# Pacing of the expert-row gathers and gate scatters beside the gate-matrix phase

A Trainium2 kernel in raw Bass, reviewed for correctness before it was run.

## The reference

~~~python
import math
import jax, jax.numpy as jnp
from jax import lax
import numpy as np
D_MODEL = 1024
BATCH = 1
SEQ = 512
DEPTH = 1
D_MIX = D_MODEL
HEAD_DIM = 64
N_Q_HEADS = 8
N_KV_HEADS = 2
Q_PER_KV = N_Q_HEADS // N_KV_HEADS
D_ATTN = N_Q_HEADS * HEAD_DIM
D_CONV = D_MIX - D_ATTN
CONV_WIDTH = 31
WINDOW = 128
BLOCK = 128
N_BUCKETS = 32
MAX_EXACT = N_BUCKETS // 2
MAX_DISTANCE = 128
D_FF = int(math.ceil(8 * D_MODEL / 3 / 256) * 256)
EPS = 1e-6
D_Q = N_Q_HEADS * HEAD_DIM
D_KV = N_KV_HEADS * HEAD_DIM
D_IN = D_Q + 2 * D_KV + 2 * D_CONV
def rms_norm(x, g):
    xf = x.astype(jnp.float32)
    y = xf * lax.rsqrt(jnp.mean(xf * xf, axis=-1, keepdims=True) + EPS)
    return (y * g.astype(jnp.float32)).astype(x.dtype)
def layer_norm(x, g, b):
    xf = x.astype(jnp.float32)
    mu = jnp.mean(xf, axis=-1, keepdims=True)
    var = jnp.mean(jnp.square(xf - mu), axis=-1, keepdims=True)
    y = (xf - mu) * lax.rsqrt(var + EPS)
    return (y * g.astype(jnp.float32) + b.astype(jnp.float32)).astype(x.dtype)
def t5_causal_bucket(dist):
    is_small = dist < MAX_EXACT
    d = jnp.maximum(dist, 1).astype(jnp.float32)
    large = MAX_EXACT + (jnp.log(d / MAX_EXACT) / math.log(MAX_DISTANCE / MAX_EXACT)
                         * (N_BUCKETS - MAX_EXACT)).astype(jnp.int32)
    large = jnp.minimum(large, N_BUCKETS - 1)
    return jnp.where(is_small, dist, large)
def conformer_conv(u, conv_dw, conv_dw_b, conv_ln_g, conv_ln_b, w_conv_pw):
    a, gate = jnp.split(u, 2, axis=-1)
    h = a * jax.nn.sigmoid(gate)
    h = lax.conv_general_dilated(
        h, conv_dw[:, None, :].astype(h.dtype), window_strides=(1,),
        padding=[(CONV_WIDTH - 1, 0)],
        dimension_numbers=("NWC", "WIO", "NWC"),
        feature_group_count=D_CONV) + conv_dw_b
    h = jax.nn.silu(layer_norm(h, conv_ln_g, conv_ln_b))
    return h @ w_conv_pw
def sliding_window_attention(q, k, v, attn_sinks, rel_bias):
    B, S = q.shape[0], q.shape[1]
    nb = S // BLOCK
    qb = q.reshape(B, nb, BLOCK, N_KV_HEADS, Q_PER_KV, HEAD_DIM)
    pad = ((0, 0), (BLOCK, 0), (0, 0), (0, 0))
    kp, vp = jnp.pad(k, pad), jnp.pad(v, pad)
    def band(t):
        prev = t[:, :S].reshape(B, nb, BLOCK, N_KV_HEADS, HEAD_DIM)
        cur = t[:, BLOCK:].reshape(B, nb, BLOCK, N_KV_HEADS, HEAD_DIM)
        return jnp.concatenate([prev, cur], axis=2)
    kb, vb = band(kp), band(vp)
    scale = 1.0 / math.sqrt(HEAD_DIM)
    s = jnp.einsum("bnqhgd,bnkhd->bnhgqk", qb, kb).astype(jnp.float32) * scale
    qi = jnp.arange(BLOCK)[:, None]
    kj = jnp.arange(2 * BLOCK)[None, :]
    dist = qi + BLOCK - kj
    in_band = (dist >= 0) & (dist < WINDOW)
    bucket = t5_causal_bucket(jnp.maximum(dist, 0))
    bias = rel_bias.astype(jnp.float32)[bucket]
    bias = jnp.transpose(bias, (2, 0, 1)).reshape(N_KV_HEADS, Q_PER_KV, BLOCK, 2 * BLOCK)
    blk = jnp.arange(nb)[:, None, None]
    valid = in_band[None] & ((blk > 0) | (kj[None] >= BLOCK))
    s = jnp.where(valid[None, :, None, None], s + bias, -jnp.inf)
    sink = attn_sinks.astype(jnp.float32).reshape(N_KV_HEADS, Q_PER_KV, 1, 1)
    m = jnp.maximum(jnp.max(s, axis=-1, keepdims=True), sink)
    p = jnp.exp(s - m)
    denom = jnp.sum(p, axis=-1, keepdims=True) + jnp.exp(sink - m)
    p = (p / denom).astype(v.dtype)
    o = jnp.einsum("bnhgqk,bnkhd->bnqhgd", p, vb)
    return o.reshape(B, S, N_Q_HEADS * HEAD_DIM)
def first_inputs(seed: int = 0) -> dict:
    key = jax.random.key(seed)
    ks = jax.random.split(key, 20)
    f = jnp.float32
    nrm = lambda k, shp, sc: jax.random.normal(k, shp, f) * sc
    gain = lambda k, n: 1.0 + 0.05 * jax.random.normal(k, (n,), f)
    return {
        "x": jax.random.normal(ks[0], (BATCH, SEQ, D_MODEL), f),
        "mix_pre_g": gain(ks[1], D_MODEL),
        "mix_post_g": gain(ks[2], D_MODEL),
        "ffn_pre_g": gain(ks[3], D_MODEL),
        "ffn_post_g": gain(ks[4], D_MODEL),
        "w_in": nrm(ks[5], (D_MODEL, D_IN), D_MODEL ** -0.5),
        "conv_dw": nrm(ks[6], (CONV_WIDTH, D_CONV), CONV_WIDTH ** -0.5),
        "conv_dw_b": nrm(ks[7], (D_CONV,), 0.02),
        "conv_ln_g": gain(ks[8], D_CONV),
        "conv_ln_b": nrm(ks[9], (D_CONV,), 0.02),
        "w_conv_pw": nrm(ks[10], (D_CONV, D_CONV), D_CONV ** -0.5),
        "attn_sinks": nrm(ks[11], (N_Q_HEADS,), 0.5),
        "rel_bias": nrm(ks[12], (N_BUCKETS, N_Q_HEADS), 0.5),
        "w_out": nrm(ks[13], (D_MIX, D_MODEL), D_MIX ** -0.5),
        "w_gate": nrm(ks[14], (D_MODEL, D_FF), D_MODEL ** -0.5),
        "w_up": nrm(ks[15], (D_MODEL, D_FF), D_MODEL ** -0.5),
        "w_down": nrm(ks[16], (D_FF, D_MODEL), D_FF ** -0.5),
    }
def first_block(x, mix_pre_g, mix_post_g, ffn_pre_g, ffn_post_g, w_in, conv_dw, conv_dw_b,
              conv_ln_g, conv_ln_b, w_conv_pw, attn_sinks, rel_bias, w_out,
              w_gate, w_up, w_down):
    B, S, _ = x.shape
    h = x
    for _layer in range(DEPTH):
        hn = rms_norm(h, mix_pre_g)
        proj = hn @ w_in
        q = proj[..., :D_Q].reshape(B, S, N_Q_HEADS, HEAD_DIM)
        k = proj[..., D_Q:D_Q + D_KV].reshape(B, S, N_KV_HEADS, HEAD_DIM)
        v = proj[..., D_Q + D_KV:D_Q + 2 * D_KV].reshape(B, S, N_KV_HEADS, HEAD_DIM)
        u = proj[..., D_Q + 2 * D_KV:]
        attn_out = sliding_window_attention(q, k, v, attn_sinks, rel_bias)
        conv_out = conformer_conv(u, conv_dw, conv_dw_b, conv_ln_g, conv_ln_b, w_conv_pw)
        mixed = jnp.concatenate([attn_out, conv_out], axis=-1) @ w_out
        h = h + rms_norm(mixed, mix_post_g)
        hn = rms_norm(h, ffn_pre_g)
        ff = (jax.nn.silu(hn @ w_gate) * (hn @ w_up)) @ w_down
        h = h + rms_norm(ff, ffn_post_g)
    return h
A_GROUPS = 4
A_GROUP_DIM = 128
A_WIDTH = A_GROUPS * A_GROUP_DIM
CHUNK = 128
N_HEADS = 4
HEAD_DIM_2 = 128
B_WIDTH = N_HEADS * HEAD_DIM_2
KV_LATENT = 256
ROT_DIM = HEAD_DIM_2 // 4
IDX_HEADS = 4
IDX_DIM = 64
IDX_ROT = IDX_DIM // 4
TOPK_MAX = 256
Q_BLOCK = 128
ROPE_THETA = 500000.0
N_BRANCHES = 2
PEER_HEADS = 8
PEER_KEY_DIM = 256
PEER_HALF = PEER_KEY_DIM // 2
N_KEYS = 128
N_EXPERTS = N_KEYS * N_KEYS
PEER_TOPK = 16
PEER_BLOCK = 128
SPLITS = (A_WIDTH, A_WIDTH, B_WIDTH, KV_LATENT, IDX_HEADS * IDX_DIM, IDX_DIM, IDX_HEADS, N_BRANCHES * D_MODEL)
IN_WIDTH = sum(SPLITS)
SPLIT_OFFSETS = tuple(int(o) for o in np.cumsum(SPLITS)[:-1])
def rms_norm_2(x, g):
    xf = x.astype(jnp.float32)
    y = xf * lax.rsqrt(jnp.mean(xf * xf, axis=-1, keepdims=True) + EPS)
    return (y * g.astype(jnp.float32)).astype(x.dtype)
def layer_norm_2(x, g, b):
    xf = x.astype(jnp.float32)
    mu = jnp.mean(xf, axis=-1, keepdims=True)
    xc = xf - mu
    y = xc * lax.rsqrt(jnp.mean(xc * xc, axis=-1, keepdims=True) + EPS)
    return (y * g.astype(jnp.float32) + b.astype(jnp.float32)).astype(x.dtype)
def partial_rope(x, pos, rot_dim):
    half = rot_dim // 2
    inv = jnp.power(jnp.float32(ROPE_THETA), -jnp.arange(half, dtype=jnp.float32) * 2.0 / rot_dim)
    ang = pos.astype(jnp.float32)[..., None] * inv
    cos = jnp.cos(ang)[:, :, None, :]
    sin = jnp.sin(ang)[:, :, None, :]
    xr = x[..., :rot_dim].astype(jnp.float32)
    x1, x2 = xr[..., :half], xr[..., half:]
    rot = jnp.concatenate([x1 * cos - x2 * sin, x2 * cos + x1 * sin], axis=-1)
    return jnp.concatenate([rot.astype(x.dtype), x[..., rot_dim:]], axis=-1)
def chunked_spatial_gating(u, v, v_g, v_b, w_s, b_s):
    bsz, s, _ = u.shape
    u = jax.nn.gelu(u)
    v = layer_norm_2(jax.nn.gelu(v), v_g, v_b)
    v = v.reshape(bsz, s // CHUNK, CHUNK, A_GROUPS, A_GROUP_DIM)
    causal = jnp.tril(jnp.ones((CHUNK, CHUNK), dtype=bool))
    w = jnp.where(causal[None], w_s, jnp.zeros_like(w_s))
    z = jnp.einsum('gts,bcsgd->bctgd', w, v) + b_s.T[None, None, :, :, None]
    return u * z.reshape(bsz, s, A_WIDTH)
def dsa_attention(q, k, v, q_idx, k_idx, w_idx):
    bsz, s = q.shape[:2]
    n_sel = min(TOPK_MAX, s // 4)
    nblk = s // Q_BLOCK
    key_pos = jnp.arange(s)
    def to_blocks(a):
        return a.reshape(bsz, nblk, Q_BLOCK, *a.shape[2:]).swapaxes(0, 1)
    def gather_rows(table, idx):
        return table[idx]
    def block_fn(args):
        blk, qb, qib, wib = args
        q_pos = blk * Q_BLOCK + jnp.arange(Q_BLOCK)
        causal = key_pos[None, :] <= q_pos[:, None]
        logits = jnp.einsum('bqhd,bsd->bqhs', qib, k_idx, preferred_element_type=jnp.float32) * (IDX_DIM ** -0.5)
        scores = jnp.einsum('bqh,bqhs->bqs', wib.astype(jnp.float32), jax.nn.relu(logits))
        scores = jnp.where(causal[None], scores, -jnp.inf)
        _, idx = lax.top_k(scores, n_sel)
        valid = idx <= q_pos[None, :, None]
        k_sel = jax.vmap(gather_rows)(k, idx)
        v_sel = jax.vmap(gather_rows)(v, idx)
        att = jnp.einsum('bqhd,bqnd->bqhn', qb, k_sel, preferred_element_type=jnp.float32) * (HEAD_DIM_2 ** -0.5)
        att = jnp.where(valid[:, :, None, :], att, jnp.float32(-1e30))
        p = jax.nn.softmax(att, axis=-1).astype(v.dtype)
        return jnp.einsum('bqhn,bqnd->bqhd', p, v_sel)
    out = lax.map(block_fn, (jnp.arange(nblk), to_blocks(q), to_blocks(q_idx), to_blocks(w_idx)))
    return out.swapaxes(0, 1).reshape(bsz, s, B_WIDTH)
def peer(xn, wq, subkeys, u_tab, v_tab):
    bsz, s, d = xn.shape
    q = (xn @ wq).reshape(bsz, s, PEER_HEADS, 2, PEER_HALF)
    sub = jnp.einsum('bshpd,hpnd->bshpn', q, subkeys, preferred_element_type=jnp.float32)
    s_top, i_top = lax.top_k(sub, PEER_TOPK)
    cand = (s_top[..., 0, :, None] + s_top[..., 1, None, :]).reshape(bsz, s, PEER_HEADS, PEER_TOPK * PEER_TOPK)
    cand_idx = (i_top[..., 0, :, None] * N_KEYS + i_top[..., 1, None, :]).reshape(bsz, s, PEER_HEADS, PEER_TOPK * PEER_TOPK)
    best, pos = lax.top_k(cand, PEER_TOPK)
    expert = jnp.take_along_axis(cand_idx, pos, axis=-1)
    gate = jax.nn.softmax(best, axis=-1)
    nb = (bsz * s) // PEER_BLOCK
    hk = PEER_HEADS * PEER_TOPK
    xt = xn.reshape(nb, PEER_BLOCK, d)
    et = expert.reshape(nb, PEER_BLOCK, hk)
    gt = gate.reshape(nb, PEER_BLOCK, hk)
    def blk(args):
        xb, eb, gb = args
        ub = u_tab[eb]
        vb = v_tab[eb]
        a = jax.nn.gelu(jnp.einsum('td,ted->te', xb, ub, preferred_element_type=jnp.float32))
        return jnp.einsum('te,ted->td', (gb * a).astype(vb.dtype), vb)
    y = lax.map(blk, (xt, et, gt))
    return y.reshape(bsz, s, d)
def second_inputs(seed: int = 0) -> dict:
    key = jax.random.key(seed)
    ks = jax.random.split(key, 24)
    f32 = jnp.float32
    L = DEPTH
    nrm = lambda k, shape, scale: jax.random.normal(k, shape, f32) * scale
    x = jax.random.normal(ks[0], (BATCH, SEQ, D_MODEL), f32)
    positions = jnp.broadcast_to(jnp.arange(SEQ, dtype=jnp.int32)[None, :], (BATCH, SEQ))
    return {
        "x": x,
        "positions": positions,
        "norm1_g": 1.0 + nrm(ks[1], (L, D_MODEL), 0.02),
        "w_in": nrm(ks[2], (L, D_MODEL, IN_WIDTH), D_MODEL ** -0.5),
        "v_norm_g": 1.0 + nrm(ks[3], (L, A_WIDTH), 0.02),
        "v_norm_b": nrm(ks[4], (L, A_WIDTH), 0.02),
        "spatial_w": nrm(ks[5], (L, A_GROUPS, CHUNK, CHUNK), CHUNK ** -0.5),
        "spatial_b": 1.0 + nrm(ks[6], (L, A_GROUPS, CHUNK), 0.1),
        "kv_norm_g": 1.0 + nrm(ks[7], (L, KV_LATENT), 0.02),
        "w_uk": nrm(ks[8], (L, KV_LATENT, HEAD_DIM_2), KV_LATENT ** -0.5),
        "w_uv": nrm(ks[9], (L, KV_LATENT, HEAD_DIM_2), KV_LATENT ** -0.5),
        "q_norm_g": 1.0 + nrm(ks[10], (L, HEAD_DIM_2), 0.02),
        "k_norm_g": 1.0 + nrm(ks[11], (L, HEAD_DIM_2), 0.02),
        "w_a_out": nrm(ks[12], (L, A_WIDTH, D_MODEL), A_WIDTH ** -0.5),
        "w_b_out": nrm(ks[13], (L, B_WIDTH, D_MODEL), B_WIDTH ** -0.5),
        "w_o": nrm(ks[14], (L, D_MODEL, D_MODEL), D_MODEL ** -0.5),
        "norm2_g": 1.0 + nrm(ks[15], (L, D_MODEL), 0.02),
        "peer_wq": nrm(ks[16], (L, D_MODEL, PEER_HEADS * PEER_KEY_DIM), D_MODEL ** -0.5),
        "peer_subkeys": nrm(ks[17], (L, PEER_HEADS, 2, N_KEYS, PEER_HALF), PEER_HALF ** -0.5),
        "peer_u": nrm(ks[18], (L, N_EXPERTS, D_MODEL), D_MODEL ** -0.5),
        "peer_v": nrm(ks[19], (L, N_EXPERTS, D_MODEL), 0.5 * PEER_HEADS ** -0.5),
    }
def second_block(x, positions, norm1_g, w_in, v_norm_g, v_norm_b, spatial_w, spatial_b, kv_norm_g, w_uk, w_uv,
              q_norm_g, k_norm_g, w_a_out, w_b_out, w_o, norm2_g, peer_wq, peer_subkeys, peer_u, peer_v):
    bsz, s, d = x.shape
    h = x
    for l in range(DEPTH):
        xn = rms_norm_2(h, norm1_g[l])
        proj = xn @ w_in[l]
        u, v, q, c_kv, q_idx, k_idx, w_idx, gates = jnp.split(proj, SPLIT_OFFSETS, axis=-1)
        y_a = chunked_spatial_gating(u, v, v_norm_g[l], v_norm_b[l], spatial_w[l], spatial_b[l])
        c_n = rms_norm_2(c_kv, kv_norm_g[l])
        k = rms_norm_2(c_n @ w_uk[l], k_norm_g[l])
        vv = c_n @ w_uv[l]
        qh = rms_norm_2(q.reshape(bsz, s, N_HEADS, HEAD_DIM_2), q_norm_g[l])
        qh = partial_rope(qh, positions, ROT_DIM)
        k = partial_rope(k[:, :, None, :], positions, ROT_DIM)[:, :, 0, :]
        qi = partial_rope(q_idx.reshape(bsz, s, IDX_HEADS, IDX_DIM), positions, IDX_ROT)
        ki = partial_rope(k_idx[:, :, None, :], positions, IDX_ROT)[:, :, 0, :]
        wi = w_idx * (IDX_HEADS ** -0.5)
        y_b = dsa_attention(qh, k, vv, qi, ki, wi)
        g = jax.nn.sigmoid(gates.reshape(bsz, s, N_BRANCHES, d))
        merged = g[:, :, 0, :] * (y_a @ w_a_out[l]) + g[:, :, 1, :] * (y_b @ w_b_out[l])
        h = h + merged @ w_o[l]
        hn = rms_norm_2(h, norm2_g[l])
        h = h + peer(hn, peer_wq[l], peer_subkeys[l], peer_u[l], peer_v[l])
    return h
def setup_inputs(seed=0):
    out = dict(first_inputs(seed))
    for name, value in second_inputs(seed + 1).items():
        if name != "x":
            out[name + "_2"] = value
    return out
def reference(
    x, mix_pre_g, mix_post_g, ffn_pre_g, ffn_post_g, w_in, conv_dw, conv_dw_b, conv_ln_g,
    conv_ln_b, w_conv_pw, attn_sinks, rel_bias, w_out, w_gate, w_up, w_down, positions_2,
    norm1_g_2, w_in_2, v_norm_g_2, v_norm_b_2, spatial_w_2, spatial_b_2, kv_norm_g_2, w_uk_2,
    w_uv_2, q_norm_g_2, k_norm_g_2, w_a_out_2, w_b_out_2, w_o_2, norm2_g_2, peer_wq_2,
    peer_subkeys_2, peer_u_2, peer_v_2,
):
    x = first_block(
        x, mix_pre_g, mix_post_g, ffn_pre_g, ffn_post_g, w_in, conv_dw, conv_dw_b, conv_ln_g,
        conv_ln_b, w_conv_pw, attn_sinks, rel_bias, w_out, w_gate, w_up, w_down,
    )
    return second_block(
        x, positions_2, norm1_g_2, w_in_2, v_norm_g_2, v_norm_b_2, spatial_w_2, spatial_b_2,
        kv_norm_g_2, w_uk_2, w_uv_2, q_norm_g_2, k_norm_g_2, w_a_out_2, w_b_out_2, w_o_2,
        norm2_g_2, peer_wq_2, peer_subkeys_2, peer_u_2, peer_v_2,
    )
_drawn_inputs = setup_inputs
def setup_inputs(seed=0):
    import zlib
    import numpy as np
    out = dict(_drawn_inputs(seed))
    spreads = {}
    factors = {'conv_ln_b': 3.159,
     'attn_sinks': 7.174,
     'norm1_g_2': 5.615,
     'v_norm_g_2': 25.198,
     'v_norm_b_2': 24.584,
     'spatial_b_2': 2.785,
     'kv_norm_g_2': 8.0,
     'q_norm_g_2': 8.0,
     'k_norm_g_2': 8.0,
     'norm2_g_2': 56.396}
    for name, (base, spread) in spreads.items():
        noise = np.random.default_rng([zlib.crc32(name.encode()), seed]).standard_normal(out[name].shape)
        drawn = base * np.exp(spread * noise) if base else spread * noise
        out[name] = __import__('jax').numpy.asarray(drawn.astype(out[name].dtype))
    for name, factor in factors.items():
        out[name] = (out[name] * factor).astype(out[name].dtype)
    return out
~~~

## The kernel before

This version passed the check below.

Parts that the change does not touch are left out, as marked.

~~~python
import math
from contextlib import ExitStack
import numpy as np
import concourse.bass as bass
from concourse import mybir
F32 = mybir.dt.float32
F32R = mybir.dt.float32r
I32 = mybir.dt.int32
U32 = mybir.dt.uint32
ALU = mybir.AluOpType
ACT = mybir.ActivationFunctionType
AX_X = mybir.AxisListType.X
P = 128
T = 512
NT = T // P
D = 1024
KD = D // P
EPS = 1e-6
NEG = -1e30
TAKEN = -3e38
HD = 64
NH = 8
WIN = 128
BUCKETS = 32
TAPS = 31
CC = 4
FF = 2816
KF = FF // P
SKEW = 3 * P
GR = 4
TOPK = min(256, T // 4)
ROUND = float(1.5 * 2 ** 23)
TURN = [6.28125, 0.0019354820251464844, -1.7484556025237907e-07]
PI_BELOW = 3.1415925
NROT = 16 + 8
NEXP = 128
N_KEYS = 128
PH = 8
SEL = 16
WIDE, NARROW = 4, 4
NSUM = WIDE * SEL + (SEL - WIDE) * NARROW
HS = PH * SEL
TD = 384
NTD = TD // P
TOK4 = 4
NFOUR = TD // TOK4
TSCAT = P
FIRST_FOUR = TSCAT // TOK4
GTOK = 64
NGT = TD // GTOK
NGSTAY = 2
TSTAY = TD - NGSTAY * GTOK
NQ = 4
NAC = 3
NAG = 4
NGA = 3
UP_BY_PART = 1
UP_BEFORE_SEL = 16
UP_AFTER_SEL = 1
GATE_UPS = 86
FIRST_GATE_UP = 2 * PH * UP_BY_PART + UP_BEFORE_SEL + UP_AFTER_SEL
LAST_GATE_UP = FIRST_GATE_UP + GATE_UPS
NGATHER = 4
EARLY = 2
SCATTERS = [0, 2, 1, 2, 1, 2, 2, 1, 2, 1, 2]
ZRUN = 64
ZBLOCKS = 8
NKEPT = 6
SENT = NEXP - NKEPT
UP_ROWS_1, UP_ROWS_2 = 112, HS
EXPS_AFTER = FIRST_GATE_UP - 5
WARM = 28
LOAD_AT = NEXP - 2 * NAG
NR, NW = 3, 3
MERGE_ORDER = [("wa", 0), ("wa", 1), ("wb", 0), ("wb", 1), ("wa", 2), ("wb", 2), ("wa", 3), ("wb", 3)]
RING = 2
def fours_of(x):
    b = x - FIRST_GATE_UP
    if not 0 <= b < GATE_UPS:
        return range(0)
    fours = NFOUR - FIRST_FOUR
    return range(FIRST_FOUR + b * fours // GATE_UPS, FIRST_FOUR + (b + 1) * fours // GATE_UPS)
def rows_until(slot):
    ups = NEXP - FIRST_GATE_UP
    after = min(slot, GATE_UPS) + max(min(slot, ups) - GATE_UPS, 0)
    rest = 2 * HS - EARLY - ups
    return EARLY + after + min(max(slot - ups, 0) * rest // (NEXP - 4), rest)
def scattered_until(row):
    heads, part = divmod(row, len(SCATTERS))
    return min(heads * SEL + sum(SCATTERS[:part]), HS)
def slot_after_row(row):
    return next(n for n in range(3 * NEXP) if rows_until(n) > row)
def t5_bucket(dist):
    exact = BUCKETS // 2
    if dist < exact:
        return dist
    large = np.float32(np.log(np.float32(dist) / np.float32(exact))) / np.float32(math.log(WIN / exact))
    return min(exact + int(np.float32(large) * np.float32(BUCKETS - exact)), BUCKETS - 1)
def shape_constants():
    onehot = np.zeros((BUCKETS + 1, SKEW), np.float32)
    for m in range(SKEW):
        dist = 2 * P - 1 - m
        onehot[t5_bucket(dist) if 0 <= dist < WIN else BUCKETS, m] = 1.0
    inv = [np.power(np.float32(500000.0), -np.arange(n, dtype=np.float32) * np.float32(2.0) / np.float32(2 * n))
           for n in (16, 8)]
    return onehot, np.concatenate(inv).astype(np.float32).reshape(1, NROT)
def block_pair_kernel(nc, A, onehot_rows, inv_freq, out):
    ctx = ExitStack()
    with ctx:
        def sb(name, shape, dt=F32, scope=ctx):
            return scope.enter_context(nc.sbuf_tensor(name, shape, dt))
        sems = {}
        def s(name):
            if name not in sems:
                sems[name] = ctx.enter_context(nc.semaphore(name))
            return sems[name]
        banks = [ctx.enter_context(nc.psum_tensor(f"bank{b}", [P, 512], F32)) for b in range(8)]
        number = {}
        def bank_of(key):
            return banks[number[key] % 8]
        def wait_full(eng, key):
            n = number[key]
            eng.wait_ge(s(f"full{n % 8}"), n // 8 + 1)
            return banks[n % 8]
        def wait_read(eng, key):
            n = number[key]
            eng.wait_ge(s(f"free{n % 8}"), n // 8 + 1)
        def frees(key):
            return s(f"free{number[key] % 8}")
        units = []
        unit_at = {}
        def unit(key, k, n, parts):
            unit_at[key] = len(units)
            units.append((k, n, parts))
        def chunked(w):
            return w.rearrange("(k p) n -> p k n", p=P)
        win = A["w_in"]
        QT = NH * HD // P
        for c in range(CC):
            for name, first in (("cg", QT + 2 + CC), ("ca", QT + 2)):
                unit((name, c), KD, P, [(0, win[first + c])])
        unit(("kk", 0), KD, P, [(0, win[QT])])
        unit(("v", 0), KD, P, [(0, win[QT + 1])])
        for c in range(4):
            unit(("q", c), KD, P, [(0, win[c])])
        def rows_unit(name, w, h, i):
            unit((name, h, i), 2, 512, [(0, w[h][:, 2 * i:2 * i + 2, :])])
        for i in range(2):
            rows_unit("wo", A["w_out"], 0, i)
        for c in range(2):
            unit(("pw", c), CC, 2 * P, [(0, A["w_conv_pw"][c])])
        for i in range(2, 4):
            rows_unit("wo", A["w_out"], 0, i)
        for i in range(4):
            rows_unit("wo", A["w_out"], 1, i)
        for c in range(KF):
            unit(("wg", c), KD, P, [(0, A["w_gate"][c])])
            unit(("wu", c), KD, P, [(0, A["w_up"][c])])
        for h in range(2):
            for i in range(KF // 2):
                rows_unit("wd", A["w_down"], h, i)
        for n, name in ((2, "ci"), (1, "qn"), (0, "vn")):
            for j in range(4):
                unit((name, j), 2, 512, [(0, A["w_in_2_vqc"][n][:, 2 * j:2 * j + 2, :])])
            if name == "ci":
                unit(("kw", 0), KD, 68, [(0, A["w_in_2_kw"][0])])
                for c in range(4):
                    unit(("u2", c), KD, P, [(0, A["w_in_2_u"][c])])
        for c in range(16):
            unit(("gt", c), KD, P, [(0, A["w_in_2_gates"][c])])
        for name, c in MERGE_ORDER:
            unit((name, c), 4, 2 * P, [(0, A["w_a_out_2" if name == "wa" else "w_b_out_2"][c])])
        for h in range(2):
            for i in range(4):
                rows_unit("wo2", A["w_o_2"], h, i)
        for c in range(2):
            unit(("wq", c), KD, P, [(0, A["peer_wq_2"][c])])
        for c in range(2 * PH):
            if c >= 2:
                unit(("wq", c), KD, P, [(0, A["peer_wq_2"][c])])
            for x in range(c * UP_BY_PART, (c + 1) * UP_BY_PART):
                unit(("u", x), KD, P, [(0, A["peer_u_2"][x])])
        for x in range(2 * PH * UP_BY_PART, NEXP):
            unit(("u", x), KD, P, [(0, A["peer_u_2"][x])])
        for x in range(NEXP):
            unit(("e", x), 1, D, [(0, A["peer_v_2"][x])])
        def heads_of(i, per):
            first = (i % 2) * (NH // 2) + (i // 2) * per
            return slice(first, first + per)
        def half_of(h):
            at = h // (NH // 2) * HD
            return slice(at, at + HD)
        ident = sb("ident", [P, P])
        ones = sb("ones", [P, P])
        eps = sb("eps", [P, 1])
        vec = sb("vec", [P, 64])
        taps = sb("taps", [P, P])
        hN = sb("hN", [P, NT, D])
        rst = sb("rst", [P, 8, NT])
        unread = sb("unread", [P, 5])
        XH = sb("XH", [P, KD, T], F32R)
        with ExitStack() as under:
            o_sb = sb("o_sb", [P, NTD, D], F32, under)
        XL = sb("XL", [P, KD, T], F32R)
        with ExitStack() as under:
            ga = sb("ga", [P, 2, TD], F32, under)
            GH = sb("GH", [P, NGA, TD], F32R, under)
            GL = sb("GL", [P, NGA, TD], F32R, under)
        sq = sb("sq", [P, RING, T])
        rt = sb("rt", [P, T])
        with ExitStack() as under:
            scat_at = sb("scat_at", [P, HS], U32, under)
            scat_gate = sb("scat_gate", [P, HS], F32, under)
            scat_expert = sb("scat_expert", [P, HS], F32, under)
        rstd = sb("rstd", [P, T])
        xn = sb("xn", [P, RING, T])
        wraw = sb("wraw", [P, NR, 1024], F32)
        WH = sb("WH", [P, NW, 1024], F32R)
        WL = sb("WL", [P, NW, 1024], F32R)
        with ExitStack() as sc:
            aH = sb("aH", [P, 4, T], F32R, sc)
            aL = sb("aL", [P, 4, T], F32R, sc)
        y = sb("y", [P, KD, T], F32)
        iota128 = sb("iota128", [P, P], F32)
        own_row = sb("own_row", [P, 1], F32)
        VROWS = [("mix_pre", KD), ("ffn_pre", KD), ("norm1", KD), ("norm2", KD),
                 ("dw_b", CC), ("ln_g", CC), ("ln_b", CC)]
        vec_col, at = {}, 0
        for name, n in VROWS:
            vec_col[name] = at
            at += n
        NV = at
        def vcol(name, c):
            return vec[:, vec_col[name] + c:vec_col[name] + c + 1]
        with ExitStack() as sc:
            hpad = sb("hpad", [P, CC, TAPS - 1 + T], F32, sc)
            cacc = sb("cacc", [P, CC, T], F32, sc)
            sg = sb("sg", [P, 2, T], F32, sc)
            kk = sb("kk", [P, T], F32, sc)
            vT = sb("vT", [P, T], F32, sc)
            v1 = sb("v1", [P, NT, P], F32, sc)
            q1 = sb("q1", [P, 4, T], F32, sc)
            biasT = sb("biasT", [P, NH, 2 * P], F32, sc)
            sc1 = sb("sc1", [P, 2, NH, 2 * P], F32, sc)
            pT1 = sb("pT1", [P, NH, 2, P], F32, sc)
            sinkb = sb("sinkb", [P, NH], F32, sc)
            st1 = sb("st1", [P, 2, 8, NH], F32, sc)
            relb = sb("relb", [BUCKETS + 1, NH], F32, sc)
            relbB = sb("relbB", [BUCKETS + 1, NH, P], F32, sc)
            oneh = sb("oneh", [BUCKETS + 1, SKEW], F32, sc)
            cln = sb("cln", [P, 2, T], F32, sc)
        tap_diag = [tile[:, a, m * P:(m + 1) * P] for tile in (xn, cln) for a in range(2) for m in range(4)]
        diags_plan = [3, 3, 2, 2, 2, 2, 2, 8, 7]
        TAP_GROUPS = [(0, 8), (8, 16), (16, 24), (24, TAPS)]
        brow = sc1[:, :, :, :].rearrange("p a h n -> p (a h n)")[:, 0:NH * SKEW].rearrange("p (h n) -> p h n", h=NH)
        skew_dram = nc.dram_tensor("skew_rows", (P, NH, SKEW), F32).ap()
        with ExitStack() as sc:
            fH = sb("fH", [P, KF, T], F32R, sc)
            fL = sb("fL", [P, KF, T], F32R, sc)
        conv_out = fH[:, 9:21, :]
        with ExitStack() as sc:
            ug = sb("ug", [P, GR, T], F32, sc)
            gt = sb("gt", [P, 2 * KD, T], F32, sc)
            vga = sb("vga", [P, 4, T], F32, sc)
            vv = sb("vv", [P, NT, P], F32, sc)
            with ExitStack() as under:
                bH = sb("bH", [P, 4, T], F32R, under)
                sb("below_bL", [P, T], F32, under)
                bL = sb("bL", [P, 4, T], F32R, under)
            qkT = sb("qkT", [P, 5, T], F32, sc)
            qiT = sb("qiT", [P, 4, T], F32, sc)
            rl = sb("rl", [P, 2, T], F32, sc)
            pT2 = sb("pT2", [P, NT, 4, P], F32, sc)
            wT = sb("wT", [P, GR, P], F32, sc)
            wukv = sb("wukv", [P, 2, 2 * P], F32, sc)
            gkv = sb("gkv", [P, 2 * P], F32, sc)
            gqk = sb("gqk", [P, 2, P], F32, sc)
            causal = sb("causal", [P, P], F32, sc)
            ck = sb("ck", [P, NT, 2 * P], F32, sc)
            widx = sb("widx", [P, NT, 4], F32, sc)
            cosin = sb("cosin", [P, 2, NT, NROT], F32, sc)
            st2 = sb("st2", [P, 112], F32, sc)
            isc1 = sb("isc1", [P, 2 * P], F32, sc)
            posi = sb("posi", [P, NT], I32, sc)
            posf = sb("posf", [P, NT], F32, sc)
            invb = sb("invb", [P, NROT], F32, sc)
# ... lines 287 to 301 left out
        HALF = T // 2
# ... lines 303 to 317 left out
        ac = sb("ac", [P, NAC, TD], F32, late)
        gidx = sb("gidx", [P, HS], U32, late)
        ggate = sb("ggate", [P, HS], F32, late)
        gdot = sb("gdot", [P, HS], F32, late)
        x_nat = sb("x_nat", [P, D], F32, late)
        with ExitStack() as sc:
# ... lines 324 to 338 left out
            hot = sb("hot", [P, 2, 2 * NT, SEL, SEL], F32, sc)
            sel = sb("sel", [P, 3, NT, HS], F32, sc)
            bsum = sb("bsum", [P, NT * PH], F32, sc)
        ijcol, gcol = sq, rt
        iota16 = iota128[:, 0:SEL]
        gd = nc.dram_tensor("gate_matrices", (NEXP, P, TSTAY), F32).ap()
        ad = nc.dram_tensor("activations", (NEXP, P, TD), F32).ap()
# ... lines 346 to 358 left out
        LOW_BY_DVE = unit_at[("u", FIRST_GATE_UP)]
        NORM_LOWS = [1] + [unit_at[key] + j for key in (("wg", 0), ("ci", 0), ("wq", 0)) for j in (1, 2)]
        BESIDE_TAPS = range(unit_at[("cg", 2)], unit_at[("q", 3)] + 1)
        TAPS_PER_LOW = 6
# ... lines 363 to 373 left out
        def _(pe):
# ... lines 375 to 427 left out
            def by_halves(n, keys, between=None):
                outs = {}
                def part(i, half):
# ... lines 431 to 435 left out
                    for k in range(KD):
                        if k % 2 == 0:
                            wait_read(pe, ("xt", n, half, k // 2))
                        mm = split(outs[i][:, tok], wh[:, k, :], wl[:, k, :], XH[:, k, tok], XL[:, k, tok], k == 0,
                                   k == KD - 1, begins=k == 0 and half == min(i, 1))
                    if half == 1:
                        full(mm, *key)
# ... lines 443 to 505 left out
            def scores(b):
# ... lines 507 to 509 left out
                w = P if b == 0 else 2 * P
                k0 = max(b - 1, 0) * P
                per = 512 // w
                for i in range(NH // per):
# ... lines 514 to 845 left out
        def store(eng):
            eng.wait_ge(s("rows_used"), 2 * HS)
            eng.dma_start(out[0, TD:T, :], hN[:, NTD, :]).then_inc(s("stored"), 16)
            for t in range(NTD):
# ... lines 850 to 855 left out
        def _(sp):
# ... lines 857 to 947 left out
            for x in range(NEXP):
                stream(unit_at[("e", x)])
                end = min(x + NAG, NEXP)
                for n in range(loaded, end):
                    load_weighing(n)
# ... lines 953 to 955 left out
        def _(pool):
# ... lines 957 to 994 left out
            pool.wait_ge(s("index_made"), 1)
            for row in range(2 * HS):
                if row >= NGATHER:
                    pool.wait_ge(s("rows_used"), row - NGATHER + 1)
                pool.indirect_dma_start(out=gathered[:, row % NGATHER, :], out_offset=None,
                                        in_=(u_rows if row < HS else v_rows)[:, :],
                                        in_offset=bass.IndirectOffsetOnAxis(ap=gidx[:, row % HS:row % HS + 1], axis=0)
                                        ).then_inc(s(f"row_landed{row % NGATHER}"), 16)
                for k in range(scattered_until(row), scattered_until(row + 1)):
                    scatter(k)
                if scattered_until(row) == HS > scattered_until(row - 1):
                    pool.wait_ge(s("scattered"), 16 * HS)
                    for four in range(NFOUR - NQ, NFOUR):
                        wait_full(pool, ("gm", four))
# ... lines 1009 to 1013 left out
        def _(act):
            cast = [0]
            arrived = [0] * NR
            def cast_to(key_or_u, ahead=2):
                u1 = key_or_u if type(key_or_u) is int else unit_at[key_or_u] + ahead
                while cast[0] <= min(u1, len(units) - 1):
                    u = cast[0]
                    k, n, parts = units[u]
# ... lines 1022 to 1398 left out
            def copy_gates(four):
# ... lines 1400 to 1406 left out
                if at + TOK4 == GTOK and tt < NGT - NGSTAY:
                    for n in range(tt * per, (tt + 1) * per):
                        wait_read(act, ("gm", n))
                    act.dma_start(gd.rearrange("i j t -> j i t")[:, :, tt * GTOK:(tt + 1) * GTOK], Gs[:, tt % 2, :, :]).then_inc(s(f"g_out{tt}"), 16)
            def activate_rows(slot):
                for n, (first, end) in enumerate(((0, UP_ROWS_1), (UP_ROWS_1, UP_ROWS_2))):
                    if slot == slot_after_row(end - 1) + 2:
                        act.wait_ge(s("rows_used"), end)
                        act.activation(gdot[:, first:end], gdot[:, first:end], ACT.Gelu_apprx_tanh).then_inc(
# ... lines 1416 to 1442 left out
        def _(dve):
# ... lines 1444 to 1527 left out
            def convolution():
                def gated(c):
                    wait_read(dve, ("cg", c))
                    src = wait_full(dve, ("ca", c))
                    dve.tensor_tensor(hpad[:, c, TAPS - 1:], src[:, :], sg[:, c % 2, :], ALU.mult).then_inc(
                        frees(("ca", c)), 1)
                before, tapped, beside = {}, [0], iter(BESIDE_TAPS)
                def tap(c, w):
                    tapped[0] += 1
                    if tapped[0] % TAPS_PER_LOW == 0:
                        low(next(beside, len(units)), s("w_beside"))
                    if w == 0:
                        gated(c)
# ... lines 1541 to 1555 left out
                for c in range(CC - 2):
                    for w in range(alone, TAPS):
# ... lines 1558 to 1560 left out
                        if c == CC - 3 and w == alone:
                            gated(CC - 1)
                for u in beside:
                    low(u, s("w_beside"))
                return lambda w: tap(CC - 2, w), range(alone, TAPS)
            def attention(tap, taps_left):
                dve.wait_ge(s("bias_landed"), 16)
                dve.wait_ge(s("sinks_landed"), 16)
                def logits(b):
# ... lines 1570 to 1581 left out
                    wait_read(dve, ("sc", b, NH // per - 1))
                    link(dve.tensor_reduce(st[:, 0, :], sc1[:, b % 2, :, 0:w], AX_X, ALU.max))
                    link(dve.tensor_tensor(st[:, 0, :], st[:, 0, :], sinkb[:, :], ALU.max))
                    dve.tensor_scalar(st[:, 1, :], st[:, 0, :], -1.0, None, ALU.mult)
                    dve.tensor_tensor(st[:, 3, :], sinkb[:, :], st[:, 0, :], ALU.subtract).then_inc(s("sink_gap"), 1)
# ... lines 1587 to 1656 left out
            def angles():
# ... lines 1658 to 1664 left out
                for f in range(2):
# ... lines 1666 to 1670 left out
                    for part in TURN[1:]:
                        link(dve.scalar_tensor_tensor(out=r, in0=turns, scalar=-part, in1=r, op0=ALU.mult, op1=ALU.add))
                    link(dve.tensor_scalar(r, r, quarter * 2 * math.pi, PI_BELOW, ALU.add, ALU.min))
                    dve.tensor_scalar(r, r, -PI_BELOW, None, ALU.max).then_inc(s("angles"), 1)
            def rotate(x, half, at, heads, signal=None):
                x1, x2 = x[:, :, 0:heads, 0:half], x[:, :, 0:heads, half:2 * half]
# ... lines 1677 to 1714 left out
            def select(b, first=0, end=TOPK // 8):
                sc = isc[b]
                for _ in range(first, end):
                    link(dve.max(m8[:, :], sc))
                    link(dve.match_replace(out=sc, in_to_replace=m8[:, :], in_values=sc, imm_value=TAKEN))
                if end == TOPK // 8:
# ... lines 1721 to 1763 left out
            def sparse_logits(b):
# ... lines 1765 to 1778 left out
                for h in range(4):
                    wait_read(dve, ("at", b, h))
                link(dve.tensor_reduce(amax[b % 2], att[b], AX_X, ALU.max))
                dve.tensor_scalar(amax[b % 2], amax[b % 2], -1.0, None, ALU.mult).then_inc(s("amax"), 1)
            def sparse_probs(b):
# ... lines 1784 to 1850 left out
            def best16(src, work, values, indices, made, ranked):
                first, rest, second = {}, {}, {}
                for t in range(NT):
                    if made:
                        dve.wait_ge(s("dve_link"), made[t])
                    first[t] = step(dve.max(values(t, 0), src(t)))
                if ranked:
                    dve.wait_ge(s("ranked"), ranked)
                for t in range(NT):
                    dve.wait_ge(s("dve_link"), first[t])
                    dve.max_index(indices(t, 0), values(t, 0), src(t))
                    rest[t] = step(dve.match_replace(out=work(t), in_to_replace=values(t, 0), in_values=src(t),
                                                     imm_value=TAKEN))
                for t in range(NT):
                    dve.wait_ge(s("dve_link"), rest[t])
                    second[t] = step(dve.max(values(t, 1), work(t)))
                for t in range(NT):
                    dve.wait_ge(s("dve_link"), second[t])
                    last = dve.max_index(indices(t, 1), values(t, 1), work(t))
                last.then_inc(s("ranked"), 1)
            def choose_experts():
# ... lines 1872 to 1990 left out
                dve.scalar_tensor_tensor(out=scat_at[:, :], in0=scat_expert[:, :], scalar=float(TSTAY),
                                         in1=own_row[:, 0:1].to_broadcast([P, HS]), op0=ALU.mult, op1=ALU.add).then_inc(
                                             s("scatter_made"), 1)
            def low(u, made=s("w_low")):
# ... lines 1995 to 2002 left out
            def use_row(row):
                dve.wait_ge(s(f"row_landed{row % NGATHER}"), 16 * (row // NGATHER + 1))
                at = gathered[:, row % NGATHER, :]
                if row == 0:
                    dve.wait_ge(s("x_nat_made"), 1)
                if row == HS:
                    dve.wait_ge(s("gates_copied"), 1)
                if row < HS:
                    dve.tensor_tensor_reduce(out=at, in0=at, in1=x_nat[:, :], scale=1.0, scalar=0.0, op0=ALU.mult, op1=ALU.add,
                                             accum_out=gdot[:, row:row + 1]).then_inc(s("rows_used"), 1)
                    return
                for n, (first, end) in enumerate(((0, UP_ROWS_1), (UP_ROWS_1, UP_ROWS_2))):
                    if row - HS == first:
                        dve.wait_ge(s("rows_active"), n + 1)
                        link(dve.tensor_tensor(gdot[:, first:end], gdot[:, first:end], ggate[:, first:end], ALU.mult))
                dve.wait_ge(s("rows_used"), row)
                dve.scalar_tensor_tensor(out=hN[:, NTD, :], in0=at, scalar=gdot[:, row - HS:row - HS + 1],
                                         in1=hN[:, NTD, :], op0=ALU.mult, op1=ALU.add).then_inc(s("rows_used"), 1)
            def use_rows(slot):
                for row in range(rows_until(slot), rows_until(slot + 1)):
                    use_row(row)
            def gate_matrices():
# ... lines 2025 to 2040 left out
                low(LOW_BY_DVE + 1)
                for row in range(EARLY):
                    use_row(row)
                for x in range(FIRST_GATE_UP, NEXP):
# ... lines 2045 to 2096 left out
def kernel(**inputs):
# ... lines 2098 to 2139 left out
    for name, value in list(laid.items()) + [("onehot_rows", onehot), ("inv_freq", inv)]:
        a = _np.ascontiguousarray(value)
        arrays[f"in_{name}"] = a
        views[name] = nc.dram_tensor(f"in_{name}", a.shape, _mybir.dt.from_np(a.dtype), kind="ExternalInput").ap()
    out = nc.dram_tensor("out", (1, T, D), F32, kind="ExternalOutput").ap()
# ... lines 2145 to 2148 left out
~~~

## The change

The change lightens the Vector engine's load while it builds the gate matrices. Instead of one gathered expert row per up-projection slot it uses six rows in seven slots, and the rows put off are spread over the later weighing slots. The gate scatters are packed into nine gathers per head instead of eleven, so that all 128 are still issued before the gate-matrix phase ends. The totals of 256 rows and 128 scatters stay the same.

~~~diff
--- before.py
+++ after.py
@@ -61,9 +61,9 @@
 FIRST_GATE_UP = 2 * PH * UP_BY_PART + UP_BEFORE_SEL + UP_AFTER_SEL
 LAST_GATE_UP = FIRST_GATE_UP + GATE_UPS
 NGATHER = 4
 EARLY = 2
-SCATTERS = [0, 2, 1, 2, 1, 2, 2, 1, 2, 1, 2]
+SCATTERS = [1, 2, 2, 2, 1, 2, 2, 2, 2]
 ZRUN = 64
 ZBLOCKS = 8
 NKEPT = 6
 SENT = NEXP - NKEPT
@@ -81,10 +81,11 @@
     fours = NFOUR - FIRST_FOUR
     return range(FIRST_FOUR + b * fours // GATE_UPS, FIRST_FOUR + (b + 1) * fours // GATE_UPS)
 def rows_until(slot):
     ups = NEXP - FIRST_GATE_UP
-    after = min(slot, GATE_UPS) + max(min(slot, ups) - GATE_UPS, 0)
-    rest = 2 * HS - EARLY - ups
+    beside = GATE_UPS * 6 // 7
+    after = min(slot, GATE_UPS) * 6 // 7 + max(min(slot, ups) - GATE_UPS, 0)
+    rest = 2 * HS - EARLY - (beside + ups - GATE_UPS)
     return EARLY + after + min(max(slot - ups, 0) * rest // (NEXP - 4), rest)
 def scattered_until(row):
     heads, part = divmod(row, len(SCATTERS))
     return min(heads * SEL + sum(SCATTERS[:part]), HS)
~~~

## The check

The check is the build for the chip, then a run in the instruction-level simulator with its race detector on. The run must end, and the outputs must be finite and agree with the reference within bounds. The ways it can end:

A. it passes
B. a data race: two accesses to the same memory (SBUF, PSUM or DRAM) that nothing orders, a PSUM bank conflict among them
C. a semaphore race: a wait that different increments can meet, or an increment or clear that is not ordered with a wait and can change what the wait sees
D. deadlock or hang: instructions wait on each other for ever, whether the build finds the cycle, the simulator stops, or the run times out
E. NaN or inf turns up in an output or on the way
F. wrong values: finite, but they differ from the reference by more than the check allows
G. a read of memory that was never written or still holds another tile's data, or an access out of bounds
H. the build refuses the kernel: no space, an operand or instruction that the hardware rules do not allow, or a check of the builder such as low-precision accumulation
I. the chip stops the program with an error

## The review, before the run

**Totals.** `FIRST_GATE_UP` is 33, `ups` is 95 and `GATE_UPS` is 86. The new `beside` is 86*6//7 = 73, so `rest` is 256 - 2 - (73 + 9) = 172. `rows_until` gives 75 at slot 86, 84 at slot 95 and 256 at slot 219. It never decreases, and the weighing slots run to 222, so every row is used once. The new `SCATTERS` sums to 16 over nine entries, so 128 scatters are still issued. These counts are sound.

**Gather ring.** The wait `rows_used, row - NGATHER + 1` and the DVE's `row_landed` wait are per row and do not depend on the schedule. There are four slots with one semaphore each. Safe.

**Row activations.** `slot_after_row(111)` becomes 116, so ACT runs the first Gelu at slot 118, after row 111 is used in slot 115. The DVE needs `rows_active` 1 at row 128, in slot 127. The second Gelu runs at slot 129, and row 240 needs it in slot 208. Both are in order.

**First scatter.** One scatter now follows the gather of row 0, where none did before. `scatter_made` comes from DVE work that appears to precede `gate_matrices`. Probably safe, though the body of `scatter` is not shown.

**Pool's stop after the last scatter.** This deserves the least trust. The test `scattered_until(row) == HS > scattered_until(row - 1)` fires once, after the gather of that same row has been issued. Pool then waits for all scatters and for `wait_full(pool, ("gm", four))` on fours 92 to 95. No later row is gathered until the PE has finished four 95.

Before the change, the stop was at row 8*11 = 88. Slots 0 to 85, which hold all the fours, used rows up to `rows_until(86) - 1` = 87. Rows 0 to 88 had been gathered by then, so the DVE could finish slot 85 with one row to spare.

After the change, the stop is at row 8*9 = 72, and Pool has gathered rows 0 to 72. The rows the DVE uses up to the end of slot 85 are 0 to 74:

- `rows_until(83)` = 2 + 498//7 = 73 and `rows_until(84)` = 74, so row 73 is used in slot 83.
- `rows_until(85)` = 74 and `rows_until(86)` = 75, so row 74 is used in slot 85.

`fours_of` places four 93 in slot 83, four 94 in slot 84 and four 95 in slot 85. If the DVE makes one-hot operands and uses rows slot by slot, it stops in slot 83 at `dve.wait_ge(s(f"row_landed{row % NGATHER}"), ...)` for row 73. Pool issues that gather only after four 95. Four 95 needs operands that the DVE makes in a later slot. The low weight parts that the PE needs for its up-projections also come from the DVE in this phase. This is a cycle: DVE waits on Pool, Pool on PE, PE on DVE.

It would be avoided only if the DVE made fours 94 and 95 before it used row 73, at least two slots ahead. The loop body of `gate_matrices` is left out, so that cannot be excluded. The old numbers, with 88 rows on both sides, suggest the two schedules were meant to meet at the slot boundary. Ten entries per head would put the stop at row 80 and remove the cycle; nine put it too early.

**Races and values.** The scatters still end with a wait on their full total, 16*HS. Row arithmetic, indices and buffers are unchanged, and rows still accumulate in the same order. If the program ends, the values should match.

Chances: A 17, B 3, C 1, D 75, E 0.5, F 1.5, G 1, H 0.5, I 0.5.

Forecast: D

## The result

The version deadlocked.

~~~text
DeadlockException: Deadlock detected!
simulate(): machine quiescent with 43 timeline(s) still parked — deadlock:
  core 0 I-12480: parked on SemWait { wait: SyncWait { sync_type: semaphore, id: 103, ant_name: Some("full0"), wait_mode: sem_ge_imm, wait_value: Some(63), wait_reg: None }, receive_overhead_ns: 0 }
  core 0 I-14483: parked on SemWait { wait: SyncWait { sync_type: semaphore, id: 103, ant_name: Some("full0"), wait_mode: sem_ge_imm, wait_value: Some(63), wait_reg: None }, receive_overhead_ns: 8 }
  core 0 I-17493: parked on SemWait { wait: SyncWait { sync_type: semaphore, id: 109, ant_name: Some("w_begun"), wait_mode: sem_ge_imm, wait_value: Some(274), wait_reg: None }, receive_overhead_ns: 8 }
  core 0 I-17495: parked on DeviceAcquire { device: Engine { engine: Activation, component: WAIT_STAGE }, role: OTHER, parts: DeviceParts { mask: 65535, mode: 0 } }
  core 0 I-21503: parked on SemWait { wait: SyncWait { sync_type: semaphore, id: 182, ant_name: Some("row_landed1"), wait_mode: sem_ge_imm, wait_value: Some(304), wait_reg: None }, receive_overhead_ns: 7 }
  core 0 I-21505: parked on DeviceAcquire { device: Engine { engine: DVE, component: WAIT_STAGE }, role: OTHER, parts: DeviceParts { mask: 65535, mode: 0 } }
  core 0 I-23356: parked on DeviceAcquire { device: Engine { engine: DVE, component: WAIT_STAGE }, role: OTHER, parts: DeviceParts { mask: 65535, mode: 0 } }
  core 0 I-8779: parked on DeviceAcquire { device: Engine { engine: PE, component: WAIT_STAGE }, role: OTHER, parts: DeviceParts { mask: 65535, mode: 0 } }
  core 0 I-8779: parked on SemWait { wait: SyncWait { sync_type: semaphore, id: 141, ant_name: Some("w_low"), wait_mode: sem_ge_imm, wait_value: Some(86), wait_reg: None }, receive_overhead_ns: 29 }
  core 0 I-8780: parked on DeviceAcquire { device: Engine { engine: PE, component: WAIT_STAGE }, role: OTHER, parts: DeviceParts { mask: 65535, mode: 0 } }
  core 0 I-8781: parked on DeviceAcquire { device: Engine { engine: PE, component: WAIT_STAGE }, role: OTHER, parts: DeviceParts { mask: 65535, mode: 0 } }
  core 0 I-8782: parked on DeviceAcquire { device: Engine { engine: PE, component: WAIT_STAGE }, role: OTHER, parts: DeviceParts { mask: 65535, mode: 0 } }
  core 0 I-8783: parked on DeviceAcquire { device: Engine { engine: PE, component: WAIT_STAGE }, role: OTHER, parts: DeviceParts { mask: 65535, mode: 0 } }
  core 0 I-8784: parked on DeviceAcquire { device: Engine { engine: PE, component: WAIT_STAGE }, role: OTHER, parts: DeviceParts { mask: 65535, mode: 0 } }
[cut]
~~~

## The repair

A later version passed the same check. Against the failing version:

~~~diff
--- before.py
+++ after.py
@@ -997,19 +997,19 @@
             for row in range(2 * HS):
                 if row >= NGATHER:
                     pool.wait_ge(s("rows_used"), row - NGATHER + 1)
                 pool.indirect_dma_start(out=gathered[:, row % NGATHER, :], out_offset=None,
                                         in_=(u_rows if row < HS else v_rows)[:, :],
                                         in_offset=bass.IndirectOffsetOnAxis(ap=gidx[:, row % HS:row % HS + 1], axis=0)
                                         ).then_inc(s(f"row_landed{row % NGATHER}"), 16)
                 for k in range(scattered_until(row), scattered_until(row + 1)):
                     scatter(k)
-                if scattered_until(row) == HS > scattered_until(row - 1):
+                if row == rows_until(GATE_UPS):
                     pool.wait_ge(s("scattered"), 16 * HS)
                     for four in range(NFOUR - NQ, NFOUR):
                         wait_full(pool, ("gm", four))
                     for tt in range(TSCAT // GTOK, NGT - NGSTAY):
                         pool.wait_ge(s(f"g_out{tt}"), 16)
                     for n in range(NAG):
                         pool.dma_start(gr[:, n, :], gd[n]).then_inc(s("first_gates_landed"), 16)
         @block.scalar
         def _(act):
~~~

## Why

**Fault.** Two schedules have to agree, and the change moved them by different amounts. Pool stops at one fixed gather to wait for the last gate matrices:

`if scattered_until(row) == HS > scattered_until(row - 1):`

With nine entries in `SCATTERS` this holds in trip 72: `scattered_until(72)` is 128 and `scattered_until(71)` is 126. With eleven entries it held in trip 88. The stop moved 16 rows earlier.

The rows used by the end of slot 85, the last slot that holds a four, fell from `rows_until(86)` = 88 to 2 + 86\*6//7 = 75. The demand moved only 13 rows earlier. Before, gathers 0 to 88 covered rows 0 to 87 with one to spare. After, gathers 0 to 72 leave two of rows 0 to 74 missing.

**Code order.**
- On Pool, trip 72 contains `wait_full(pool, ("gm", four))` for fours 92 to 95. The `indirect_dma_start` of row 73 comes after it.
- On the DVE, row 73 falls in slot 83, since `rows_until(83)` is 73 and `rows_until(84)` is 74. `fours_of` puts fours 93, 94 and 95 in slots 83, 84 and 85.
- On the PE, whose code is left out, the dump shows the next instructions behind a wait on `w_low`, which the DVE's `low` raises.

**The message.** A wait for `row_landed1` at 304 is 16\*(18 + 1), so the row is 4\*18 + 1 = 73. That is the DVE, held by Pool's unissued gather. A `full0` wait at 63 fits Pool's `wait_full`, held by the PE. The PE instruction I-8779 is parked on `w_low` at 86, held by DVE work queued after row 73. The cycle closes. I-17495, on ACT, is parked as well.

**Repair.** The only changed line is

`if row == rows_until(GATE_UPS):`

`rows_until(86)` is now 75, so Pool stops after gather 75. Rows 73 and 74 are on their way before it waits, and the DVE can pass slot 85. Row 75 is first used in slot 86, after every four. One gather is again to spare, as in the passing version, where the same expression gives 88. All scatters are issued by trip 71, so `pool.wait_ge(s("scattered"), 16 * HS)` still follows the last of them.

This is a cure. The stop is now derived from the DVE's row schedule instead of from where the scatters happen to end. The new `SCATTERS` and `rows_until` stay as they were. That later version passed.

**Not settled.** The dump is cut and the loop body of `gate_matrices` is left out. Which of fours 92 to 95 Pool had reached, which engine owns each of the two `full0` waits, and what should raise `w_begun` to 274 are not shown. A ten-entry `SCATTERS` (stop at row 80) is not run.

## On a chip

The same cycle would hang a chip: these are ordinary semaphore waits, and no timing lets Pool issue row 73 before the wait it stands behind. This rests on the code and on the Trainium skill's "Debugging Trainium Hangs", which lists an unsatisfiable set of semaphore waits as a cause of hangs; no chip run is shown.

## The review in hindsight

The review was right. The deciding step was to turn both schedules into row numbers: "Pool has gathered rows 0 to 72. The rows the DVE uses up to the end of slot 85 are 0 to 74". It then named row 73 as the row where the DVE would stop, and the tool's 304 on `row_landed1` decodes to exactly that row. It also noted that "The low weight parts that the PE needs for its up-projections also come from the DVE", which matches the `w_low` wait on which the PE was parked.

Comparing with the old version, where both numbers were 88, gave evidence about the loop body that is left out. The proposal of ten entries would, by the counts, supply the missing gathers but keep the stop tied to the scatter list. The repair that ran instead ties the stop to `rows_until`.

## What to carry to other kernels

When an in-order queue stops in the middle of its work to wait for another engine, count what it has issued by then against what that engine, and every engine it depends on, consumes before the wait can be satisfied. When a change moves both the stop and the consumption, compute both with real numbers; here, counted to the end of slot 85, they moved 16 and 13 rows and a spare of one became a shortage of two. Derive the place of the stop from the consumer's schedule, not from a list that happens to end near it, and check that whatever else the stop waits for on its own queue, here the scatters, is issued before it.
